# A change to a kernel

A Trainium2 kernel in Tile. Each change is traced through the code before it is run; then its result is given, and at the end why.

## The inputs

From the reference program:

~~~python
D_MODEL = 1024
BATCH = 1
SEQ = 1024
DEPTH = 1
GRID_W = 64
CTX_LEN = 256
FF_HALF = 2816
F_GROUPS = 4
F_GROUP_DIM = 128
F_WIDTH = F_GROUPS * F_GROUP_DIM
M_HEADS = 4
M_HEAD_DIM = 256
M_WIDTH = M_HEADS * M_HEAD_DIM
CONV_K = 3
CHUNK = 128
N_ADA = 9
EPS = 1e-6
COL_F = 0
COL_Q = COL_F + F_WIDTH
COL_K = COL_Q + M_WIDTH
COL_V = COL_K + M_WIDTH
COL_O = COL_V + M_WIDTH
COL_GATES = COL_O + M_WIDTH
COL_BR = COL_GATES + 4 * M_HEADS
IN_WIDTH = COL_BR + 2 * D_MODEL
kernel_name = "hybrid_fourier_mlstm_dit_layer"
_drawn_inputs = setup_inputs
def setup_inputs(seed: int = 0) -> dict:
    key = jax.random.key(seed)
    ks = jax.random.split(key, 20)
    nrm = lambda k, shape, s: jax.random.normal(k, shape, jnp.float32) * s
    D = D_MODEL
    b_in = nrm(ks[10], (DEPTH, IN_WIDTH), 0.02)
    f_bias = jnp.linspace(3.0, 6.0, M_HEADS, dtype=jnp.float32)
    b_in = b_in.at[:, COL_GATES + M_HEADS:COL_GATES + 2 * M_HEADS].add(f_bias)
    b_in = b_in.at[:, COL_GATES + 3 * M_HEADS:COL_GATES + 4 * M_HEADS].add(f_bias)
    return {
        "x": nrm(ks[0], (BATCH, SEQ, D), 1.0),
        "c": nrm(ks[1], (BATCH, D), 1.0),
        "ctx": nrm(ks[2], (BATCH, CTX_LEN, D), 1.0),
        "c_ctx": nrm(ks[3], (D,), 1.0),
        "w_ada": nrm(ks[4], (DEPTH, D, N_ADA * D), D ** -0.5),
        "b_ada": nrm(ks[5], (DEPTH, N_ADA * D), 0.02),
        "norm_g": 1.0 + nrm(ks[6], (DEPTH, 6, D), 0.05),
        "w13_a": nrm(ks[7], (DEPTH, D, 2 * FF_HALF), D ** -0.5),
        "w2_a": nrm(ks[8], (DEPTH, FF_HALF, D), FF_HALF ** -0.5),
        "w_in": nrm(ks[9], (DEPTH, D, IN_WIDTH), D ** -0.5),
        "b_in": b_in,
        "conv_w": nrm(ks[11], (DEPTH, CONV_K, 2 * M_WIDTH), CONV_K ** -0.5),
        "conv_b": nrm(ks[12], (DEPTH, 2 * M_WIDTH), 0.02),
        "head_g": 1.0 + nrm(ks[13], (DEPTH, M_WIDTH), 0.05),
        "w_four": nrm(ks[14], (DEPTH, F_WIDTH, D), F_WIDTH ** -0.5),
        "w_mproj": nrm(ks[15], (DEPTH, M_WIDTH, D), M_WIDTH ** -0.5),
        "w_out": nrm(ks[16], (DEPTH, D, D), D ** -0.5),
        "w13_b": nrm(ks[17], (DEPTH, D, 2 * FF_HALF), D ** -0.5),
        "w2_b": nrm(ks[18], (DEPTH, FF_HALF, D), FF_HALF ** -0.5),
    }
def setup_inputs(seed=0):
    import zlib
    import numpy as np
    out = dict(_drawn_inputs(seed))
    spreads = {}
    factors = {'ctx': 3.633, 'conv_b': 8.0, 'head_g': 3.81}
    for name, (base, spread) in spreads.items():
        noise = np.random.default_rng([zlib.crc32(name.encode()), seed]).standard_normal(out[name].shape)
        drawn = base * np.exp(spread * noise) if base else spread * noise
        out[name] = __import__('jax').numpy.asarray(drawn.astype(out[name].dtype))
    for name, factor in factors.items():
        out[name] = (out[name] * factor).astype(out[name].dtype)
    return out
~~~

## The kernel

This version passes the check below. Parts that the changes do not touch are left out, as marked.

~~~python
import math
from collections import deque
from contextlib import ExitStack
import numpy as np
import concourse.bass as bass
import concourse.tile as tile
from concourse import mybir
F32 = mybir.dt.float32
F32R = mybir.dt.float32r
AF = mybir.ActivationFunctionType
ALU = mybir.AluOpType
P = 128
D = 1024
ND = D // P
SEQ = 1024
CTX = 256
TB = 512
NB = SEQ // TB
FF = 2816
NF = FF // P
HEADS = 4
DH = 256
# ... lines 23 to 28 left out
class Kernel:
    def __init__(self, tc, es, a, out):
        self.tc, self.nc, self.a, self.out = tc, tc.nc, a, out
        pool = lambda name, **kw: es.enter_context(tc.tile_pool(name=name, bufs=1, **kw))
        self.sb = pool("sb")
        self.ps = pool("ps", space=bass.MemoryType.PSUM)
        self.dr = pool("dr", space=bass.MemoryType.DRAM)
        self.n = 0
        self.bg = deque()
        self.ahead = deque()
# ... lines 39 to 44 stand in the diff
        while self.deferred:
            self.deferred.popleft()[1]()
    def tick(self, part):
        for d in self.deferred:
# ... lines 49 to 54 stand in the diff
                next(self.bg[0])
                self.credit -= 1.0
            except StopIteration:
                self.bg.popleft()
    def drain(self):
        self.flush()
        while self.bg:
            for _ in self.bg.popleft():
                pass
            self.flush()
    def later(self, *gens, rate=1.0):
        self.bg.extend(gens)
        self.rate = rate
    def name(self, s):
        self.n += 1
        return f"{s}_{self.n}"
    def const(self, shape, name, dt=F32):
        return self.sb.tile(shape, dt, tag=name, name=name)
    SLOTS = {"u": 16, "g": 36, "st": 4, "m": 4, "o": 8, "t": 3, "b": 2, "rb": 2, "acc": 1, "ld": 2, "wa": 2}
    def slot(self, tag, dt=F32, shape=None):
        t = self.sb.tile([P, SLOT], dt, tag=tag, bufs=self.SLOTS[tag], name=self.name(tag))
        return t if shape is None else t[:, :shape]
    def s512(self, tag, dt=F32):
        return self.slot(tag, dt)[:, :TB]
    def mm(self):
# ... lines 80 to 87 stand in the diff
        return self.sb.tile(shape, dt, tag=name, bufs=bufs, name=self.name(name))
    def wload(self, srcs):
        raw = self.sb.tile([P, 1024], F32, tag="wr", bufs=3, name=self.name("wr"))
        a = srcs[0].shape[1]
        o = 0
        for x in srcs:
            b = x.shape[2]
            self.nc.sync.dma_start(raw[:, : a * sum(y.shape[2] for y in srcs)].rearrange(
                "p (a b) -> p a b", a=a)[:, :, o : o + b], x)
            o += b
        return raw
    def wunit(self, src):
        nc = self.nc
        srcs = src if isinstance(src, list) else [src]
        a = srcs[0].shape[1]
        bs = [x.shape[2] for x in srcs]
        raw = self.ahead.popleft() if self.ahead else self.wload(srcs)
        hi = self.sb.tile([P, 1024], F32R, tag="wh", bufs=3, name=self.name("wh"))
        lo = self.sb.tile([P, 1024], F32R, tag="wl", bufs=3, name=self.name("wl"))
        rv, hv, lv = (t[:, : a * sum(bs)].rearrange("p (a b) -> p a b", a=a) for t in (raw, hi, lo))
        nc.scalar.copy(hv, rv)
        nc.vector.tensor_tensor(lv, rv, hv.bitcast(F32), op=ALU.subtract)
        return hv, lv
    def split_act(self, hi, lo, src):
        self.nc.scalar.copy(hi, src)
        self.nc.vector.tensor_tensor(lo, src, hi.bitcast(F32), op=ALU.subtract)
    def mm3(self, out, st, mv, first, last):
        sh, sl = st
        mh, ml = mv
        mul = self.nc.tensor.matmul
        mul(out, sh, mh, start=first, stop=False)
        mul(out, sh, ml, start=False, stop=False)
        mul(out, sl, mh, start=False, stop=last)
    def setup(self):
# ... lines 122 to 134 left out
        def rows(parts, n, name, eng):
            t = self.s512("ld")
            r0 = 0
            for src in parts:
                src = src.rearrange("(r c) -> r c", c=P)
# ... lines 140 to 144 left out
            col = self.const([P, n], name)
# ... lines 146 to 150 left out
        self.sc = self.const([P, ND, 2], "sc")
        nc.scalar.activation(self.sc[:, :, 0], ca[:, 0:8], AF.Silu)
        nc.scalar.activation(self.sc[:, :, 1], ca[:, 8:16], AF.Silu)
        self.rows = rows
# ... lines 155 to 157 left out
    def setup_rest(self):
        nc, a = self.nc, self.a
        flat = lambda x: x.rearrange("a b -> (a b)")
        rows = self.rows
# ... lines 162 to 180 left out
    def ada_first(self):
        nc = self.nc
        w = self.a["w_ada"][0]
        for hf in range(2):
            for ch in (1, 0):
                c0 = ch * D + hf * TB
                pt = self.mm()
                for k in range(ND):
                    t = self.s512("g")
                    nc.sync.dma_start(t, w[k * P : (k + 1) * P, c0 : c0 + TB])
                    nc.tensor.matmul(pt[:2, :], self.sc[:, k, :], t, start=k == 0, stop=k == ND - 1)
                row = self.s512("t")
                nc.scalar.copy(row[:2, :], pt[:2, :])
                self.ada_cols(row, (0, 1), ch, hf)
            if hf == 0:
                w13 = self.a["w13_a"][0].rearrange("(k p) c -> p k c", p=P)
# ... lines 197 to 210 stand in the diff
                        if k == 0:
                            nc.vector.tensor_scalar_mul(acc[s], t, self.sc[:, k, s : s + 1])
                        else:
                            nc.vector.scalar_tensor_tensor(acc[s], t, self.sc[:, k, s : s + 1], acc[s],
                                                           op0=ALU.mult, op1=ALU.add)
# ... lines 216 to 227 stand in the diff
        nc = self.nc
        pc = self.aux()
        for d in range(4):
            nc.tensor.transpose(pc[:, 2 * d : 2 * d + 2], row[:2, d * P : (d + 1) * P], self.ident[:2, :2])
        j = slice(ch * 8 + hf * 4, ch * 8 + hf * 4 + 4)
        pv = pc[:, :8].rearrange("p (d s) -> p d s", s=2)
        for s in streams:
            nc.vector.tensor_tensor(self.ada[s][:, j], pv[:, :, s], self.b_ada[:, j], op=ALU.add)
    def pre(self, s, i, halves=(0, 1)):
        nc = self.nc
        key = ("pre", s, i)
        if key not in self.sgl:
            self.sgl[key] = self.const([P, ND], f"pre{s}{i}")
        t = self.sgl[key]
        ada, g = self.ada[s], self.norm_g
        o, n = 4 * halves[0], 4 * len(halves)
        nc.vector.scalar_tensor_tensor(
            t[:, o : o + n], ada[:, (3 * i + 1) * 8 + o : (3 * i + 1) * 8 + o + n], 1.0,
            g[:, 2 * i * 8 + o : 2 * i * 8 + o + n], op0=ALU.add, op1=ALU.mult)
        return t, ada[:, 3 * i * 8 : 3 * i * 8 + 8]
# ... lines 248 to 261 left out
    def rows_bcast(self, rstd, n):
        pt = self.aux()
        for j in range(n):
            self.nc.tensor.matmul(pt[:, j * P : (j + 1) * P], rstd[:, j : j + 1].to_broadcast([P, P]), self.ident,
                                  start=True, stop=True)
        return pt[:, : n * P]
    def sumsq(self, tiles, T, out, name=None):
        nc = self.nc
        acc = self.slot("acc")[:, :T]
        for d in range(ND):
            if d == 0:
                nc.scalar.activation(acc, tiles[d], AF.Square)
            else:
                sq = self.slot("b")[:, :T]
                nc.scalar.activation(sq, tiles[d], AF.Square)
                nc.vector.tensor_tensor(acc, acc, sq, op=ALU.add)
            yield
        n = T // P
        pt = self.aux()
        for j in range(n):
# ... lines 282 to 288 stand in the diff
        ssq = self.small([P, 16], "x_ssq")
        tiles = [self.slot("o")[:, :T] for _ in range(ND)] if keep else []
        for j0 in range(0, n, 2):
# ... lines 292 to 301 stand in the diff
            for d0 in range(0, ND, 2):
                pt = self.aux("qc" if d0 % 4 else "aux")
                for i in range(2):
                    for j in range(2):
                        o = i * 256 + j * P
                        c = ((d0 + i) % 4) * P
                        nc.tensor.transpose(pt[:, o : o + P], xs[j, d0 // 4][:, c : c + P], self.ident)
                pv = pt.rearrange("p (i t) -> p i t", i=2)
                tok = slice(j0 * P, (j0 + 2) * P)
                if keep:
# ... lines 312 to 318 stand in the diff
                yield
        tot = self.small([P, 16], "x_tot")
        sv = ssq[:, : 2 * n].rearrange("p (j h) -> p j h", h=2)
        nc.vector.tensor_tensor(tot[:, :n], sv[:, :, 0], sv[:, :, 1], op=ALU.add)
        out += [xT, self.rstd_of(tot[:, :n], n, D, f"rx_{name}"), tiles]
    def spill(self, scr, tiles):
        for d, t in enumerate(tiles):
            self.nc.sync.dma_start(scr[d * P : (d + 1) * P, :], t)
            yield
    def prenorm(self, tiles, rstd, T, s, i, u, stages=None):
        nc = self.nc
        hi, lo = u
        pt = self.rows_bcast(rstd[0], T // P)
        rb = self.slot("rb")[:, :T]
        nc.scalar.copy(rb, pt)
        if stages is None:
            sc, sh = self.pre(s, i)
        for d in range(ND):
            if stages is not None and d % 4 == 0:
                hf = next(stages)
                sc, sh = self.pre(s, i, (hf,))
# ... lines 340 to 343 left out
            nc.scalar.activation(hi[d], t, AF.Identity, bias=sh[:, d : d + 1])
            nc.vector.scalar_tensor_tensor(lo[d], t, sh[:, d : d + 1], hi[d].bitcast(F32),
                                           op0=ALU.add, op1=ALU.subtract)
    def reload(self, scr, T, c0=0):
        def f(d):
            t = self.slot("ld")[:, :T]
            self.nc.gpsimd.dma_start(t, scr[d * P : (d + 1) * P, c0 : c0 + T])
            return t
        return f
    def new_u(self, tag="u"):
# ... lines 354 to 380 stand in the diff
        for dp in range(ND // 2):
            pd = [self.mm(), self.mm()]
            for k0 in range(0, nk, 4):
                wh, wl = self.wunit(w[:, k0 : min(k0 + 4, nk), dp * 256 : (dp + 1) * 256])
# ... lines 385 to 393 stand in the diff
                res.append(o)
        return res
    def gain(self, s, i):
        if ("post", s, i) not in self.sgl:
            self.sgl["post", s, i] = self.post(s, i)
        return self.sgl["post", s, i]
    def residual(self, o, T, s, i, base, scr=None, c0=0, r=None, name=None):
# ... lines 401 to 405 left out
        sg = self.gain(s, i)
        pt = self.rows_bcast(q[0], T // P)
        rb = self.slot("rb")[:, :T]
# ... lines 409 to 418 left out
    def ffn_ctx_in(self, w13, uh, ul):
# ... lines 420 to 422 left out
        for c in range(6):
# ... lines 424 to 428 left out
            for k0 in range(0, ND, 2):
                cols = [h * FF + c * 512 for h in range(2)]
# ... lines 431 to 435 left out
                for h, src in enumerate(units):
                    ww = self.wunit(src)
# ... lines 438 to 445 left out
            for tt in range(2):
                pa = halves[0][tt][:, :wid]
                pb = halves[1][tt][:, :wid] if c < 5 else halves[0][tt][:, 256:512]
                sil = self.s512("t")
# ... lines 450 to 454 left out
    def ctx_turn(self, gt, n, g):
        nc = self.nc
        for f2 in range(n):
# ... lines 458 to 464 left out
            gh, gl = self.s512(tag, F32R), self.s512(tag, F32R)
# ... lines 466 to 468 left out
    def ffn_ctx_out(self, w2, g):
        nc = self.nc
        w = w2.rearrange("(k p) c -> p k c", p=P)
        pd = [[self.mm(), self.mm()], [self.mm(), self.mm()]]
        for k in range(NF):
            wh, wl = self.wunit(w[:, k : k + 1, :])
# ... lines 475 to 483 left out
        for tt in range(2):
            for h in range(2):
                o = self.s512("o")
                nc.vector.tensor_copy(o, pd[tt][h])
                junk = self.s512("b")
# ... lines 489 to 496 left out
        rstd = self.rstd_of(tot[:, :2], 2, D)
        for tt in range(2):
# ... lines 499 to 502 left out
        sg = self.gain(1, 0)
# ... lines 504 to 536 left out
        for tt in range(ntt):
            sinks(tt, ps[tt])
    def bias_row(self, col, tag="rb"):
# ... lines 540 to 544 left out
        def sink(tt, pt):
            c = base + tt
            for i in range(2):
                t = v[i][c // 2][:, (c % 2) * 257 : (c % 2) * 257 + 257]
                nc.vector.tensor_tensor(t[:, :256], pt[:, i * 256 : (i + 1) * 256], brow[:, i * 256 : (i + 1) * 256],
                                        op=ALU.add)
                nc.gpsimd.memset(t[:, 256:257], 1.0)
# ... lines 552 to 554 left out
        raw = self.sb.tile([P, 1024], F32, tag="wr", bufs=3, name=self.name("wr"))
        hi = self.sb.tile([P, 1024], F32R, tag="wh", bufs=3, name=self.name("wh"))
        lo = self.sb.tile([P, 1024], F32R, tag="wl", bufs=3, name=self.name("wl"))
        src = self.s512("b")[:, :P].rearrange("p (k c) -> p k c", k=ND)
# ... lines 559 to 567 left out
    def gate_rows(self, psums, T, m0, full, nm):
        nc = self.nc
        R = 36
        n = T // P
        NC = n * len(psums)
        sm = lambda k: self.const([R, k], self.name("gr"))
        dirs = ((slice(0, 4), 1), (slice(32, 36), -1))
        bl, cml, mm, mi, ml, dec = (self.small([R, 9], f"gr{i}", bufs=1) for i in range(6))
# ... lines 576 to 636 left out
        cols = self.const([P, nq, NC, 8], f"cols_{nm}")
# ... lines 638 to 676 left out
    def ctx_project(self, u):
        nc = self.nc
        uh, ul = u
# ... lines 680 to 684 left out
        gates = self.gate_rows([pg], CTX, None, False, "c")
# ... lines 686 to 710 left out
            def sink(tt, pt, raw=raw):
                raw[tt] = self.s512("u")
                nc.scalar.copy(raw[tt], pt)
# ... lines 714 to 722 left out
        self.drain()
    def ctx_states(self, heads, kt, va, gates):
        nc = self.nc
        cols, rs, db, mo = gates
# ... lines 727 to 730 left out
        C = None
        for n, (h, d, c) in enumerate(todo):
# ... lines 733 to 738 left out
            C = N
# ... lines 740 to 744 left out
        ww = self.wunit(w[:, :, col : col + P])
# ... lines 746 to 753 left out
        def sink(ps):
            for b in range(NB):
                t = self.s512("b")
                nc.scalar.activation(t, ps[b], AF.Tanh, bias=self.hp[:, pc : pc + 1], scale=0.5)
                nc.gpsimd.dma_start(scr[r * P : (r + 1) * P, b * TB : (b + 1) * TB], t)
# ... lines 759 to 762 left out
        def sink(ps):
            xs = [self.slot("wa") for _ in range(NB)]
            bias = self.prm[:, 72 + ct : 73 + ct]
            ev = lambda o, i: nc.scalar.activation(o, i, AF.Identity, bias=bias)
            nc.gpsimd.memset(xs[0][:, 0:1], 0.0)
            nc.gpsimd.memset(xs[1][:, TB + 1 : TB + 2], 0.0)
            ev(xs[0][:, 1 : TB + 1], ps[0])
            ev(xs[1][:, 1 : TB + 1], ps[1])
            nc.vector.tensor_copy(xs[1][:, 0:1], xs[0][:, TB : TB + 1])
            nc.vector.tensor_copy(xs[0][:, TB + 1 : TB + 2], xs[1][:, 1:2])
            for b in range(NB):
                self.conv(xs[b], TB, ct, outs[b])
        self.feat_major(C_Q + ct * P, u2, sink)
        return outs
    def mlstm_head(self, h, q, k, v, gates):
        nc = self.nc
        cols, rs, db, _ = gates
        at = lambda t, i, c: t[i][c // 4][:, (c % 4) * P : (c % 4 + 1) * P]
        col = lambda qn, c, d: cols[:, qn, c, d * 4 + h : d * 4 + h + 1]
        col2 = lambda qn, c: cols[:, qn, c, :].rearrange("p (d h) -> p d h", d=2)[:, :, h]
        st = []
# ... lines 784 to 813 left out
        def weights(c):
            A, B = self.s512("m"), self.s512("m")
# ... lines 816 to 841 left out
            dn, rd, sc = den[:, 4:6], den[:, 6:8], den[:, 8:10]
# ... lines 843 to 858 left out
        def values(c):
# ... lines 860 to 865 left out
            rstd = self.rstd_of(den[:, 10:11], 1, DH)
# ... lines 867 to 895 left out
    def fourier_cols(self, u2):
# ... lines 897 to 901 left out
        for b in range(NB):
            def sink(tt, pt):
                z = self.s512("g")
                nc.vector.tensor_tensor(z, pt, br, op=ALU.add)
                self.defer(lambda z=z, r0=b * TB + tt * P: turn(z, r0), 0.5 + 0.5 * tt)
# ... lines 907 to 915 left out
    def fourier_rest(self):
# ... lines 917 to 920 left out
        self.yf = self.scratch([4, P, 8, P], "yf")
        for j in range(8):
# ... lines 923 to 928 left out
            for g2 in range(2):
# ... lines 930 to 936 left out
                for i in range(2):
                    dst = Y[i].rearrange("p (g t) -> p g t", g=4)[:, 2 * g2 : 2 * g2 + 2, :]
                    (nc.scalar.copy if i else nc.vector.tensor_copy)(dst, pv[:, :, i, :])
            pt = self.mm()
            for i in range(2):
                nc.tensor.matmul(pt, kh[:, i * P : (i + 1) * P], Y[i], start=i == 0, stop=i == 1)
# ... lines 943 to 971 stand in the diff
        for d in range(ND):
            if d % 2 == 0:
                uf = self.wunit(wf[:, :, d * P : (d + 2) * P])
            pf, pm = self.mm(), self.mm()
            c = slice((d % 2) * P, (d % 2 + 1) * P)
            self.tick(2 / 3)
            for k in range(4):
                self.mm3(pf, (uf[0][:, k, c], uf[1][:, k, c]), yf[k], k == 0, k == 3)
            um = self.wunit(wm[:, :, d * P : (d + 1) * P])
# ... lines 981 to 987 stand in the diff
            nc.vector.scalar_tensor_tensor(tf, tf, 1.0, pf, op0=ALU.add, op1=ALU.mult)
            nc.vector.scalar_tensor_tensor(tm, tm, 1.0, pm, op0=ALU.add, op1=ALU.mult)
            nc.vector.tensor_tensor(tf, tf, tm, op=ALU.add)
            tag = "g" if d < 6 else "st"
            h, l = self.s512(tag, F32R), self.s512(tag, F32R)
# ... lines 993 to 999 stand in the diff
            for hf in range(2):
                pt = self.aux()
                for i in range(4):
                    nc.tensor.transpose(pt[:, i * P : (i + 1) * P], hs[hf * 4 + i][:, j * P : (j + 1) * P], self.ident)
                o = self.s512("t")
                (nc.scalar.copy if hf else nc.vector.tensor_copy)(o, pt)
                r = b * TB + j * P
                nc.gpsimd.dma_start(self.out[0, r : r + P, hf * TB : (hf + 1) * TB], o)
                yield
# ... lines 1009 to 1021 stand in the diff
    def final(self, w2, g, h2t, b):
        nc = self.nc
# ... lines 1024 to 1047 stand in the diff
                        c = slice(h * TB, (h + 1) * TB)
                        self.mm3(pd[tt][h], (g[k][0][:, s], g[k][1][:, s]), (wh[:, 0, c], wl[:, 0, c]),
                                 k == 0, k == NF - 1)
            for tt in range(2):
                ssq = self.small([P, 16], "x_ssq")
# ... lines 1053 to 1064 stand in the diff
        nc, a = self.nc, self.a
        w13, w2 = a["w13_a"][0], a["w2_a"][0]
        x = a["x"][0]
        block = lambda t, b: t[b * TB : (b + 1) * TB, :]
        ctx_u = lambda us: ([t[:, :CTX] for t in us], [t[:, CTX : 2 * CTX] for t in us])
        xl, xc = [[], []], []
        self.setup()
        for _ in self.load_x(block(x, 0), TB, "0", xl[0], keep=True):
            pass
        u = self.new_u()
# ... lines 1075 to 1106 stand in the diff
        self.later(self.ctx_residual(os, ssq, self.reload(xc[0], CTX), self.h1c, rc1), rate=2.0)
        gw = self.gate_weights()
        pg = [self.mm() for _ in range(NB)]
        for b in range(NB):
            for k in range(ND):
                self.mm3(pg[b][:100, :], (gw[0][:, k, :], gw[1][:, k, :]), (u2[b][0][k], u2[b][1][k]),
                         k == 0, k == ND - 1)
            t = self.s512("m")
            nc.scalar.copy(t[:100, :], pg[b][:100, :])
            pg[b] = t
        uc = ctx_u([self.slot("u", F32R) for _ in range(ND)])
        self.later(self.prenorm(self.reload(self.h1c, CTX), rc1, CTX, 1, 1, uc), rate=2.0)
        self.fourier_cols(u2)
        self.drain()
# ... lines 1121 to 1131 stand in the diff
                for b in range(NB):
                    self.tok_major(C_V + h * DH,
                                   lambda k, tt: (u2[b][0][k][:, tt * P : (tt + 1) * P],
                                                  u2[b][1][k][:, tt * P : (tt + 1) * P]),
                                   4, self.v_sink(v, NCH, b * 4, br))
            k = [self.qk_proj(8 + 2 * h + i, u2) for i in range(2)]
            q = [None, None]
            self.later(self.mlstm_head(h, q, k, v[h % 2], gates), rate=5.0)
            for i in range(2):
                q[i] = self.qk_proj(2 * h + i, u2)
            self.rate = 5.0
            if h == 0:
                self.fourier_rest()
# ... lines 1145 to 1175 stand in the diff
    def cs(n):
        i = np.arange(n)
        ph = 2.0 * np.pi * ((i[:, None] * i[None, :]) % n) / n
        return np.cos(ph), np.sin(ph)
# ... lines 1180 to 1212 left out
~~~

## The check

Each version is built for the chip and then run in the instruction-level simulator with its race detector on. The run must end, and the outputs must be finite and agree with the reference within bounds. A version can fail by a data race, a semaphore race, a deadlock, NaN or inf, wrong values, a read of memory that it has not written, or a refusal by the build. The simulator fills memory that was never written with NaN and refuses most reads of bytes that still belong to an earlier tile. Tile gives a tile its slot at its first write; tiles of one tag take their slots in the order in which the code first writes them, while other ready work may be reordered; a deadlock over slots is found when the kernel is built. The race detector takes semaphore waits and drains, with what follows from them, as order. Queue order serves between TensorE's matmuls and transposes, except in the row-tile case below; on another engine it does not order a compute instruction's write after an earlier compute instruction's read, whatever the distance. It also counts as data races, when nothing orders them, two engines on one PSUM bank and 32-partition quadrant, reads included; two matmuls from different row tiles of one tiling mode into one bank and quadrant; and two Pool instructions in which different Q7 cores both read or both write the same 16 partitions, the cores being counted from each operand's start partition. A wait on an engine's compute instruction covers its earlier compute instructions. Most reads of SBUF or PSUM bytes last written under another tensor's name are refused, padding included.

## Change 1, to the kernel above

~~~diff
--- before.py
+++ after.py
@@ -39,6 +39,7 @@
         self.deferred = deque()
         self.rate = 1.0
         self.credit = 0.0
+        self.side, self.side_rate, self.side_credit = None, 0.0, 0.0
     def defer(self, fn, parts=1.0):
         self.deferred.append([parts, fn])
     def flush(self):
@@ -49,6 +50,11 @@
             d[0] -= part
         while self.deferred and self.deferred[0][0] <= 0:
             self.deferred.popleft()[1]()
+        if self.side is not None:
+            self.side_credit += self.side_rate * part
+            while self.side_credit >= 1.0:
+                self.side_credit -= 1.0
+                next(self.side, None)
         self.credit = min(self.credit + self.rate * part, 8.0)
         while self.bg and self.credit >= 1.0:
             try:
@@ -80,8 +86,6 @@
         return self.ps.tile([P, TB], F32, tag="mm", bufs=4, name=self.name("mm"))
     def aux(self, tag="aux"):
         return self.ps.tile([P, TB], F32, tag=tag, bufs=2, name=self.name(tag))
-    def gslot(self, f):
-        return self.s512("g" if f < 18 else "st" if f < 20 else "m", F32R)
     def scratch(self, shape, name):
         return self.dr.tile(shape, F32, tag=name, name=name)
     def small(self, shape, name, bufs=2, dt=F32):
@@ -197,14 +201,14 @@
                 for col in (0, FF, P):
                     self.ahead.append(self.wload([w13[:, :, col : col + P]]))
             yield hf
-    def ada_rest(self, streams, chunks):
+    def ada_rest(self, streams, chunks, tags=("wa", "u", "u", "b")):
         nc = self.nc
         w = self.a["w_ada"][0]
         for ch in chunks:
             for hf in range(2):
-                acc = {s: self.s512("o") for s in streams}
+                acc = {s: self.s512(tags[1]) for s in streams}
                 for k in range(ND):
-                    t = self.s512("wa")
+                    t = self.s512(tags[0])
                     nc.sync.dma_start(t, w[k * P : (k + 1) * P, ch * D + hf * TB : ch * D + (hf + 1) * TB])
                     yield
                     for s in streams:
@@ -216,12 +220,12 @@
                 yield
                 pr = self.aux()
                 for s in streams:
-                    ah, al = self.s512("o", F32R), self.s512("o", F32R)
+                    ah, al = self.s512(tags[2], F32R), self.s512(tags[2], F32R)
                     self.split_act(ah, al, acc[s])
                     for i, part in enumerate((ah, al)):
                         nc.tensor.matmul(pr[:2, :], self.sel[:, s, :], part, start=s == streams[0] and i == 0,
                                          stop=s == streams[-1] and i == 1)
-                row = self.s512("b")
+                row = self.s512(tags[3])
                 nc.scalar.copy(row[:2, :], pr[:2, :])
                 self.ada_cols(row, streams, ch, hf)
     def ada_cols(self, row, streams, ch, hf):
@@ -282,7 +286,7 @@
             nc.tensor.matmul(pt[:, j : j + 1], acc[:, j * P : (j + 1) * P], self.ones, start=True, stop=True)
         out.append(self.rstd_of(pt[:, :n], n, D, name))
         yield
-    def load_x(self, src, T, name, out, keep=False):
+    def load_x(self, src, T, name, out, keep=False, tag="o"):
         nc = self.nc
         n = T // P
         xT = self.scratch([D, T], f"xT_{name}")
@@ -292,10 +296,10 @@
             xs = {}
             for j in range(2):
                 for hf in range(2):
-                    x = xs[j, hf] = self.s512("g" if keep else "o")
+                    x = xs[j, hf] = self.s512("g" if keep else tag)
                     r = (j0 + j) * P
                     nc.sync.dma_start(x, src[r : r + P, hf * TB : (hf + 1) * TB])
-                    junk = self.s512("b")
+                    junk = self.s512("b" if tag == "o" else tag)
                     q = 2 * (j0 + j) + hf
                     nc.scalar.activation(junk, x, AF.Square, accum_out=ssq[:, q : q + 1])
                 yield
@@ -312,7 +316,7 @@
                     for i in range(2):
                         nc.scalar.copy(tiles[d0 + i][:, tok], pv[:, i, :])
                 else:
-                    o = self.s512("o")
+                    o = self.s512(tag)
                     nc.scalar.copy(o, pt)
                     nc.gpsimd.dma_start(xT[d0 * P : (d0 + 2) * P, tok].rearrange("(i p) t -> p i t", p=P),
                                         o.rearrange("p (i t) -> p i t", i=2))
@@ -354,27 +358,203 @@
         hs = [self.s512(tag, F32R) for _ in range(ND)]
         ls = [self.s512(tag, F32R) for _ in range(ND)]
         return hs, ls
-    def ffn_in(self, w13, uh, ul):
+    NP = NF // 2
+    def operands(self, tiles, rstd, u, s, i, out):
+        nc = self.nc
+        uh, ul = u
+        pt = self.rows_bcast(rstd[0], TB // P)
+        rb = self.s512("rb")
+        nc.scalar.copy(rb, pt)
+        sc, sh = self.pre(s, i)
+        out[1], out[2] = (uh[:4], ul[:4]), (uh[4:], ul[4:])
+        for n in (6, 5, 7, 4, 3):
+            out[n] = ([], [])
+        for k in range(4):
+            pair = {6: "g", 5: "g", 7: "g", 4: "g", 3: "g" if k < 2 else "st"}
+            new = {}
+            for n in (6, 5, 7, 4, 3):
+                new[n] = hi, lo = self.s512(pair[n], F32R), self.s512(pair[n], F32R)
+                out[n][0].append(hi)
+                out[n][1].append(lo)
+            x1, x2 = tiles(k), tiles(k + 4)
+            u1, u2, s1 = self.s512("b"), self.s512("wa"), self.s512("b")
+            yield
+            nc.gpsimd.tensor_tensor(u1, uh[k].bitcast(F32), ul[k].bitcast(F32), op=ALU.add)
+            nc.gpsimd.tensor_tensor(u2, uh[k + 4].bitcast(F32), ul[k + 4].bitcast(F32), op=ALU.add)
+            a, b = sh[:, k : k + 1], sh[:, k + 4 : k + 5]
+            nc.vector.scalar_tensor_tensor(x1, x1, sc[:, k : k + 1], rb, op0=ALU.mult, op1=ALU.mult)
+            nc.scalar.activation(x1, x1, AF.Identity, bias=a)
+            nc.vector.scalar_tensor_tensor(x2, x2, sc[:, k + 4 : k + 5], rb, op0=ALU.mult, op1=ALU.mult)
+            yield
+            nc.vector.scalar_tensor_tensor(s1, x2, b, x1, op0=ALU.add, op1=ALU.add)
+            hi, lo = new[4]
+            nc.scalar.activation(hi, x2, AF.Identity, bias=b)
+            nc.vector.scalar_tensor_tensor(lo, x2, b, hi.bitcast(F32), op0=ALU.add, op1=ALU.subtract)
+            nc.vector.tensor_tensor(x1, u1, x1, op=ALU.subtract)
+            yield
+            nc.vector.tensor_tensor(u1, s1, u1, op=ALU.subtract)
+            nc.vector.tensor_tensor(u2, u2, u1, op=ALU.subtract)
+            for n, t in ((6, u1), (5, s1), (7, x1), (3, u2)):
+                self.split_act(*new[n], t)
+                yield
+    def glu(self, p, g, gate, gs, j, b):
+        f = p + j * self.NP
+        self.nc.vector.tensor_tensor(gate, g, gate, op=ALU.mult)
+        self.nc.gpsimd.dma_start(gs[f * P : (f + 1) * P, b * TB : (b + 1) * TB], gate)
+    def pair_weights(self, w, q, n0, W, p1s):
+        nc = self.nc
+        p, h = q // 2, q % 2
+        col = h * FF + p * P
+        cols = (col, col + self.NP * P)
+        if q % 2 == 0:
+            raw = [self.wload([w[:, :, c : c + P]]) for c in cols]
+            b11, b21, b12, b22 = (raw[i][:, o : o + TB] for i in range(2) for o in (0, TB))
+        else:
+            raw = [[self.s512(tag) for _ in range(2)] for tag in ("b", "ld")]
+            for c, r in zip(cols, raw):
+                for t, k in zip(r, (0, 4)):
+                    nc.sync.dma_start(t.rearrange("p (k c) -> p k c", c=P), w[:, k : k + 4, c : c + P])
+            (b11, b21), (b12, b22) = raw
+        if p < n0:
+            W["p1"] = self.s512("rb")
+            nc.sync.dma_start(W["p1"], p1s[q])
+        yield "raw"
+        unit = lambda tag: self.sb.tile([P, 1024], F32R, tag=tag, bufs=3, name=self.name(tag))
+        new = lambda: (self.s512("o", F32R), self.s512("o", F32R))
+        if p >= n0:
+            hi, lo = unit("wh"), unit("wl")
+            for n, b in ((1, b11), (2, b21)):
+                c = slice((n - 1) * TB, n * TB)
+                W[n] = hi[:, c], lo[:, c]
+                if q % 2:
+                    self.split_act(*W[n], b)
+            if q % 2 == 0:
+                self.split_act(hi, lo, raw[0])
+        t3, t2 = self.s512("wa"), self.s512("wa")
+        nc.vector.tensor_tensor(t3, b22, b12, op=ALU.subtract)
+        nc.vector.tensor_tensor(t2, t3, b11, op=ALU.add)
+        yield 1
+        W[6] = new()
+        self.split_act(*W[6], t2)
+        yield 6
+        W[7] = new()
+        self.split_act(*W[7], t3)
+        yield 7
+        W[4] = new()
+        nc.vector.tensor_tensor(b21, b21, t2, op=ALU.subtract)
+        self.split_act(*W[4], b21)
+        yield 4
+        W[5] = new()
+        nc.vector.tensor_tensor(b12, b12, b11, op=ALU.subtract)
+        self.split_act(*W[5], b12)
+        yield 5
+        W[3] = unit("wh")[:, :TB], unit("wl")[:, :TB]
+        self.split_act(*W[3], b22)
+        yield 3
+    def pair_products(self, q, n0, W, U, gs, gates):
+        nc = self.nc
+        p, h = q // 2, q % 2
+        def product(n):
+            wh, wl = W[n]
+            acc = self.mm()
+            for k in range(4):
+                self.tick(1 / 8)
+                c = slice(k * P, (k + 1) * P)
+                self.mm3(acc, (wh[:, c], wl[:, c]), (U[n][0][k], U[n][1][k]), k == 0, k == 3)
+            return acc
+        def sink(t, j, b):
+            if h == 0:
+                gates[j, b] = self.s512("m")
+                nc.scalar.activation(gates[j, b], t, AF.Silu)
+            else:
+                self.glu(p, t, gates.pop((j, b)), gs, j, b)
+        add = lambda o, x, y: nc.vector.tensor_tensor(o, x, y, op=ALU.add)
+        if p >= n0:
+            p1 = self.s512("t")
+            nc.scalar.copy(p1, product(1))
+            yield 1
+        else:
+            p1 = W["p1"]
+        u2 = self.s512("t")
+        add(u2, product(6), p1)
+        yield 6
+        if p >= n0:
+            add(p1, product(2), p1)
+            sink(p1, 0, 0)
+            yield 2
+        u3 = self.s512("t")
+        add(u3, product(7), u2)
+        yield 7
+        t = self.s512("t")
+        add(t, product(4), u3)
+        sink(t, 0, 1)
+        yield 4
+        p5 = product(5)
+        add(u3, p5, u3)
+        add(u2, p5, u2)
+        sink(u3, 1, 1)
+        yield 5
+        add(u2, product(3), u2)
+        sink(u2, 1, 0)
+        yield 3
+    def ffn_in(self, w13, n0, first, U, gs):
         nc = self.nc
         w = w13.rearrange("(k p) c -> p k c", p=P)
-        g = []
-        for f in range(NF):
-            ab = []
-            for col in (f * P, FF + f * P):
-                ww = self.wunit(w[:, :, col : col + P])
-                pt = self.mm()
-                for k in range(ND):
-                    self.tick(1 / 8)
-                    self.mm3(pt, (ww[0][:, k, :], ww[1][:, k, :]), (uh[k], ul[k]), k == 0, k == ND - 1)
-                ab.append(pt)
-            sil = self.s512("t")
-            nc.scalar.activation(sil, ab[0], AF.Silu)
-            nc.vector.tensor_tensor(sil, ab[1], sil, op=ALU.mult)
-            gh, gl = self.gslot(f), self.gslot(f)
-            self.split_act(gh, gl, sil)
-            g.append((gh, gl))
-        return g
-    def proj_out(self, w2, g):
+        p1s = self.scratch([2 * n0, P, TB], self.name("p1s"))
+        N = 2 * self.NP
+        W, gates = [{} for _ in range(N)], {}
+        prep = [self.pair_weights(w, q, n0, W[q], p1s) for q in range(N)]
+        prod = [self.pair_products(q, n0, W[q], U, gs, gates) for q in range(N)]
+        upto = lambda q, stage: q < N and next(x for x in prep[q] if x == stage)
+        for p in range(n0):
+            if p == n0 - 1:
+                self.drain()
+            ws = [self.wunit(w[:, :, c : c + P]) for c in (p * P, FF + p * P)]
+            if p == n0 - 1:
+                upto(0, "raw")
+                upto(0, 3)
+                upto(1, "raw")
+            p1 = []
+            for o in (0, 4):
+                for h in range(2):
+                    pt = self.mm()
+                    for k in range(o, o + 4):
+                        self.tick(1 / 8)
+                        self.mm3(pt, (ws[h][0][:, k, :], ws[h][1][:, k, :]), (first[0][k], first[1][k]),
+                                 k == o, k == o + 3)
+                    if o == 0:
+                        t = self.s512("t")
+                        nc.scalar.copy(t, pt)
+                        nc.gpsimd.dma_start(p1s[2 * p + h], t)
+                        p1.append(t)
+                    elif h == 0:
+                        gate = self.s512("m")
+                        nc.vector.tensor_tensor(gate, pt, p1[0], op=ALU.add)
+                        nc.scalar.activation(gate, gate, AF.Silu)
+                    else:
+                        nc.vector.tensor_tensor(pt, pt, p1[1], op=ALU.add)
+                        self.glu(p, pt, gate, gs, 0, 0)
+        for q in range(N):
+            upto(q + 2, "raw")
+            upto(q + 1, 1)
+            if q == N - 1:
+                yield
+            for n in prod[q]:
+                if n not in (1, 2):
+                    upto(q + 1, n)
+                if q == N - 1 and n in (6, 7, 4):
+                    yield
+    def g_loader(self, gs, b):
+        early = ("b", "ld", "wa", "rb") if b == 0 else ("st", "st", "m", "m")
+        def f(g):
+            k = len(g)
+            raw = self.wload([gs[k * P : (k + 2) * P, b * TB : (b + 1) * TB].rearrange("(a p) c -> p a c", p=P)])
+            for i in range(2):
+                tag = early[k + i] if k < 4 else "g"
+                g.append((self.s512(tag, F32R), self.s512(tag, F32R)))
+                self.split_act(*g[-1], raw[:, i * TB : (i + 1) * TB])
+        return f
+    def proj_out(self, w2, g, load=None, then=None, g2=None):
         w = w2.rearrange("(k p) c -> p k c", p=P)
         nk = w.shape[1]
         res = []
@@ -385,9 +565,14 @@
                 for kk in range(wh.shape[1]):
                     k = k0 + kk
                     self.tick(1 / 4)
+                    if load is not None and k % 2 == 0 and len(g) < nk:
+                        load(g)
                     for j in range(2):
                         c = slice(j * P, (j + 1) * P)
                         self.mm3(pd[j], (wh[:, kk, c], wl[:, kk, c]), g[k], k == 0, k == nk - 1)
+                    if then is not None and dp == ND // 2 - 1:
+                        if k in (0, 1) or k > 4 and k % 2:
+                            then(g2)
             for j in range(2):
                 o = self.s512("o")
                 self.nc.scalar.copy(o, pd[j])
@@ -943,29 +1128,34 @@
             o = self.s512("b")
             nc.scalar.copy(o, pt)
             nc.gpsimd.dma_start(self.yf[:, :, j, :].rearrange("g p t -> p g t"), o.rearrange("p (g t) -> p g t", g=4))
-    def merge(self, b):
-        nc, a = self.nc, self.a
-        yf, hm = [], []
+    def merge_in(self, b, tags, out):
+        nc = self.nc
+        yf, hm = out
         c0 = b * TB
         for g in range(4):
             t = self.s512("ld")
             src = self.yf[g].rearrange("p j (r c) -> p j r c", c=8)[:, :, b * 8 : (b + 1) * 8, :]
             nc.gpsimd.dma_start(t.rearrange("p (j r c) -> p j r c", j=8, r=8), src)
             tv = t.rearrange("p (j r c) -> p r j c", j=8, r=8)
-            h, l = self.s512("g", F32R), self.s512("g", F32R)
+            h, l = self.s512(tags[g], F32R), self.s512(tags[g], F32R)
             v = lambda x: x.rearrange("p (r j c) -> p r j c", r=8, j=8)
             nc.scalar.copy(v(h), tv)
             nc.vector.tensor_tensor(v(l), tv, v(h).bitcast(F32), op=ALU.subtract)
             yf.append((h, l))
+            yield
         for d in range(ND):
             rows = slice(d * P, (d + 1) * P)
             t, o = self.s512("ld"), self.s512("wa")
             nc.gpsimd.dma_start(t, self.hn[rows, c0 : c0 + TB])
             nc.gpsimd.dma_start(o, self.th_o[rows, c0 : c0 + TB])
             nc.vector.scalar_tensor_tensor(t, o, 1.0, t, op0=ALU.add, op1=ALU.mult)
-            h, l = self.s512("g", F32R), self.s512("g", F32R)
+            h, l = self.s512(tags[4 + d], F32R), self.s512(tags[4 + d], F32R)
             self.split_act(h, l, t)
             hm.append((h, l))
+            yield
+    def merge(self, b, yf, hm):
+        nc, a = self.nc, self.a
+        c0 = b * TB
         y = []
         wf = a["w_four"][0].rearrange("(k p) c -> p k c", p=P)
         wm = a["w_mproj"][0].rearrange("(k p) c -> p k c", p=P)
@@ -981,7 +1171,7 @@
             for k in range(ND):
                 self.tick(1 / 10)
                 self.mm3(pm, (um[0][:, k, :], um[1][:, k, :]), hm[k], k == 0, k == ND - 1)
-            tf, tm = self.s512("wa"), self.s512("wa")
+            tf, tm = self.s512("t"), self.s512("wa")
             rows = slice(d * P, (d + 1) * P)
             nc.gpsimd.dma_start(tf, self.th_f[rows, c0 : c0 + TB])
             nc.gpsimd.dma_start(tm, self.th_m[rows, c0 : c0 + TB])
@@ -993,7 +1183,7 @@
             nc.scalar.activation(h, tf, AF.Copy, scale=0.5)
             nc.vector.scalar_tensor_tensor(l, tf, 0.5, h.bitcast(F32), op0=ALU.mult, op1=ALU.subtract)
             y.append((h, l))
-        return self.proj_out(a["w_out"][0], y)
+        return y
     def store_out(self, hs, b):
         nc = self.nc
         for j in range(TB // P):
@@ -1009,13 +1199,13 @@
     def to_tokens(self, scr, b, dst):
         nc = self.nc
         for d in range(ND):
-            t = self.s512("ld")
+            t = self.s512("u")
             nc.gpsimd.dma_start(t, scr[d * P : (d + 1) * P, b * TB : (b + 1) * TB])
             yield
             pt = self.aux("qc")
             for j in range(4):
                 nc.tensor.transpose(pt[:, j * P : (j + 1) * P], t[:, j * P : (j + 1) * P], self.ident)
-            o = self.s512("b")
+            o = self.s512("u")
             nc.scalar.copy(o, pt)
             nc.gpsimd.dma_start(dst[:, d * P : (d + 1) * P].rearrange("(j p) c -> p j c", p=P),
                                 o.rearrange("p (j c) -> p j c", j=4))
@@ -1024,24 +1214,27 @@
         w = w2.rearrange("(k p) c -> p k c", p=P)
         sg = self.gain(0, 2)
         rows = []
-        for h in range(2):
-            pt = self.rows_bcast(sg[:, 4 * h : 4 * h + 4], 4)
-            rows.append(self.s512("rb"))
-            nc.scalar.copy(rows[h], pt)
         for pair in range(2):
             if pair == 0:
                 pd = [[self.mm(), self.mm()], [self.mm(), self.mm()]]
             else:
                 pd = [[self.aux(), self.aux()], [self.aux("qc"), self.aux("qc")]]
             base = []
-            for tt in range(2):
-                r = (2 * pair + tt) * P
-                for h in range(2):
-                    t = self.s512("o")
-                    nc.sync.dma_start(t, h2t[r : r + P, h * TB : (h + 1) * TB])
-                    base.append(t)
             for k in range(NF):
                 wh, wl = self.wunit(w[:, k : k + 1, :])
+                self.tick(1)
+                if k == 17:
+                    self.drain()
+                    for tt in range(2):
+                        r = (2 * pair + tt) * P
+                        for h in range(2):
+                            t = self.s512("o")
+                            nc.sync.dma_start(t, h2t[r : r + P, h * TB : (h + 1) * TB])
+                            base.append(t)
+                    for h in range(2 if pair == 0 else 0):
+                        pt = self.rows_bcast(sg[:, 4 * h : 4 * h + 4], 4)
+                        rows.append(self.s512("rb"))
+                        nc.scalar.copy(rows[h], pt)
                 for tt in range(2):
                     s = slice((2 * pair + tt) * P, (2 * pair + tt + 1) * P)
                     for h in range(2):
@@ -1053,12 +1246,15 @@
                 for h in range(2):
                     junk = self.s512("b")
                     nc.scalar.activation(junk, pd[tt][h], AF.Square, accum_out=ssq[:, h : h + 1])
+                ts = []
+                for h in range(2):
+                    t = self.s512("t" if tt else "m")
+                    nc.vector.tensor_tensor(t, pd[tt][h], rows[h], op=ALU.mult)
+                    ts.append(t)
                 nc.vector.tensor_tensor(ssq[:, 2:3], ssq[:, 0:1], ssq[:, 1:2], op=ALU.add)
                 rstd = self.rstd_of(ssq[:, 2:3], 1, D)
-                for h in range(2):
-                    t = self.s512("t")
-                    nc.vector.scalar_tensor_tensor(t, pd[tt][h], rstd, rows[h], op0=ALU.mult, op1=ALU.mult)
-                    (nc.gpsimd if h else nc.vector).tensor_tensor(t, t, base[2 * tt + h], op=ALU.add)
+                for h, t in enumerate(ts):
+                    nc.vector.scalar_tensor_tensor(t, t, rstd, base[2 * tt + h], op0=ALU.mult, op1=ALU.add)
                     r = b * TB + (2 * pair + tt) * P
                     nc.sync.dma_start(self.out[0, r : r + P, h * TB : (h + 1) * TB], t)
     def run(self):
@@ -1075,32 +1271,40 @@
         for _ in self.prenorm(lambda d: xl[0][2][d], xl[0][1:], TB, 0, 0, u, self.ada_first()):
             pass
         self.setup_rest()
-        self.later(self.spill(xl[0][0], xl[0][2]), self.load_x(block(x, 1), TB, "1", xl[1]), self.ada_rest([0, 1], [2]),
-                   self.load_x(a["ctx"][0], CTX, "c", xc), rate=1.5)
+        U = {}
+        def second():
+            yield from self.operands(self.reload(xl[1][0], TB), xl[1][1:], u, 0, 0, U)
+        self.later(self.spill(xl[0][0], xl[0][2]), self.load_x(block(x, 1), TB, "1", xl[1]),
+                   second(), rate=5.0)
         self.credit = -10.0
         self.h1c = self.scratch([D, CTX], "h1c")
         self.h1 = self.scratch([D, SEQ], "h1")
+        gs = self.scratch([FF, SEQ], "gs")
         rc1, r1 = [], [[], []]
+        g = [[], []]
+        load = [self.g_loader(gs, b) for b in range(NB)]
+        for _ in self.ffn_in(w13, 9, u, U, gs):
+            load[0](g[0])
+            load[0](g[0])
+        self.later(self.load_x(a["ctx"][0], CTX, "c", xc, tag="u"), self.ada_rest([0, 1], [2, 3], "uuuu"),
+                   rate=2.2)
         for b in range(NB):
-            g = self.ffn_in(w13, *u)
-            self.drain()
             if b == 0:
-                u = self.new_u()
-                self.later(self.prenorm(self.reload(xl[1][0], TB), xl[1][1:], TB, 0, 0, u), rate=0.5)
+                o = self.proj_out(w2, g[0], load[0], load[1], g[1])
             else:
-                uc = ctx_u([self.slot("u", F32R) for _ in range(ND)])
-                self.later(self.prenorm(self.reload(xc[0], CTX), xc[1:], CTX, 1, 0, uc), rate=0.5)
-            o = self.proj_out(w2, g)
+                o = self.proj_out(w2, g[1])
             self.drain()
             self.later(self.residual(o, TB, 0, 0, self.reload(xl[b][0], TB), self.h1, b * TB, r1[b], f"r1_{b}"),
-                       rate=2.0)
+                       rate=1.5)
             if b == 0:
-                self.later(self.ada_rest([0, 1], [3, 4]), self.ada_rest([0], [5, 6, 7, 8]), rate=3.0)
+                uc = ctx_u([self.slot("u", F32R) for _ in range(ND)])
+                self.later(self.prenorm(self.reload(xc[0], CTX), xc[1:], CTX, 1, 0, uc),
+                           self.ada_rest([0, 1], [4]), rate=3.0)
         u2 = []
         def enter(b):
             u2.append(self.new_u("g"))
             yield from self.prenorm(self.reload(self.h1, TB, b * TB), r1[b], TB, 0, 1, u2[b])
-        self.later(enter(0), enter(1), rate=1.0)
+        self.later(enter(0), enter(1), rate=1.3)
         g = self.ffn_ctx_in(w13, *uc)
         os, ssq = self.ffn_ctx_out(w2, g)
         self.drain()
@@ -1121,11 +1325,15 @@
         self.ctx_project(uc)
         gates = self.gate_rows(pg, TB, self.m0, True, "l")
         self.hn = self.scratch([D, SEQ], "hn")
+        xm = [([], []), ([], [])]
         self.th_o, self.th_f, self.th_m = (self.scratch([D, SEQ], f"th_{i}") for i in "ofm")
         fill = [(col, pc, scr, r) for col, pc, scr in ((C_O, 88, self.th_o), (C_BR, 96, self.th_f),
                                                        (C_BR + D, 104, self.th_m)) for r in range(ND)]
         v = None
+        self.side_rate = 3.0
         for h in range(HEADS):
+            if h == 1:
+                self.side = self.ada_rest([0], [5, 6, 7, 8], ("ld", "acc", "rb", "b"))
             if h % 2 == 0:
                 v = [[self.slot("u") for _ in range(4)] for _ in range(2)]
                 br = self.bias_row(C_V + h * DH)
@@ -1145,31 +1353,40 @@
             for col, pc, scr, r in fill[h * 6 : h * 6 + 6]:
                 self.gate_proj(col + r * P, pc + r, scr, r, u2)
             self.drain()
+            if h == HEADS - 1:
+                for _ in self.merge_in(0, "u" * 8 + "g" * 4, xm[0]):
+                    pass
+        for _ in self.side:
+            pass
+        self.side = None
         self.h2 = self.scratch([D, SEQ], "h2")
         r2 = [[], []]
-        nxt = None
+        U, g, gs = {}, [[], []], self.scratch([FF, SEQ], "gs2")
+        load = [self.g_loader(gs, b) for b in range(NB)]
         for b in range(NB):
-            o = self.merge(b)
+            y = self.merge(b, *xm[b])
+            self.drain()
+            if b == 0:
+                self.later(self.merge_in(1, "g" * 12, xm[1]), rate=2.0)
+            o = self.proj_out(a["w_out"][0], y)
             self.drain()
             self.later(self.residual(o, TB, 0, 1, self.reload(self.h1, TB, b * TB), self.h2, b * TB, r2[b], f"r2_{b}"),
                        rate=2.0)
             if b == 0:
-                nxt = self.new_u()
-                self.later(self.prenorm(self.reload(self.h2, TB), r2[0], TB, 0, 2, nxt), rate=2.0)
+                u = self.new_u()
+                self.later(self.prenorm(self.reload(self.h2, TB), r2[0], TB, 0, 2, u), rate=2.0)
+            else:
+                self.later(self.operands(self.reload(self.h2, TB, TB), r2[1], u, 0, 2, U), rate=5.0)
         w13, w2 = a["w13_b"][0], a["w2_b"][0]
-        for b in range(NB):
-            g = self.ffn_in(w13, *nxt)
-            self.drain()
-            if b == 1:
-                self.final(w2, g, h2t, b)
-                break
-            nxt = self.new_u()
-            self.later(self.prenorm(self.reload(self.h2, TB, TB), r2[1], TB, 0, 2, nxt), rate=0.5)
-            o = self.proj_out(w2, g)
-            self.drain()
-            h2t = self.scratch([TB, D], "h2t")
-            self.later(self.residual(o, TB, 0, 2, self.reload(self.h2, TB)), self.store_out(o, b),
-                       self.to_tokens(self.h2, 1, h2t), rate=1.0)
+        for _ in self.ffn_in(w13, 9, u, U, gs):
+            load[0](g[0])
+            load[0](g[0])
+        h2t = self.scratch([TB, D], "h2t")
+        self.later(self.to_tokens(self.h2, 1, h2t), rate=1.0)
+        o = self.proj_out(w2, g[0], load[0], load[1], g[1])
+        self.drain()
+        self.later(self.residual(o, TB, 0, 2, self.reload(self.h2, TB)), self.store_out(o, 0), rate=3.0)
+        self.final(w2, g[1], h2t, 1)
 _INS = ["x", "c", "ctx", "c_ctx", "w_ada", "b_ada", "norm_g", "w13_a", "w2_a", "w_in", "b_in", "conv_w", "conv_b",
         "head_g", "w_four", "w_mproj", "w_out", "w13_b", "w2_b"]
 def constants():
~~~

### Trace

1. Diff in order.
- `__init__`, `tick`: a second generator `side`, with its own credit.
- `gslot` removed.
- `ada_rest` takes tags; `load_x` takes a tag.
- New `operands`, `glu`, `pair_weights`, `pair_products`: seven products in place of eight. `ffn_in` spills to `gs` in DRAM.
- `g_loader`, and `proj_out` with `load`/`then`.
- `merge` split into `merge_in` and `merge`, with `tf` on tag `t`.
- `to_tokens` on `u`.
- `final`: late base loads, `m`/`t` tags, a drain at k=17.
- `run` reordered.

2. Is the algebra right? A11=`uh[:4]`, A12=`uh[4:]`, A21=x1, A22=x2. `operands` gives S1=x1+x2 (n=5), S2=S1−A11 (6), A11−A21 (7), A22 (4), A12−S2 (3). The weights are T3=B22−B12 (7), T2=T3+B11 (6), B21−T2 (4), B12−B11 (5), B22 (3). Then U2=P1+P6 and U3=U2+P7. U3+P4 goes to `sink(t,0,1)`, U3+P5 to `(1,1)`, U2+P5+P3 to `(1,0)`, P1+P2 to `(0,0)`. These are Winograd's formulas with T4's sign folded in. `b21` is overwritten only after W[2] has been split from it, and `b12` only after `t3` has read it. The bias enters x1 once, by the activation, and x2 once in `s1` and once in W4's operand. Correct.

3. Is every row of `gs` written? f=p+11j. For p<9 the first pass writes (j=0,b=0), and the other three come from `sink`. For p=9,10 `if p >= n0` writes (0,0). All 22 by 2 blocks are covered. `p1s[q]` for q=0..17 is written at `p1s[2 * p + h]` before the q loop reads q≥2; q=0 and 1 are requested at p=8, after p=0 wrote them. q=16 and 17 are written in p=8 and read from q=14 on.

4. Generator stages: `upto(0,"raw")`, `upto(0,3)`, `upto(1,"raw")`; at q=0 `upto(2,"raw")`, `upto(1,1)`, then 6,7,4,5,3 in the order `pair_weights` yields. The generator expression does not close the list's generator. At q=21 `q < N` stops it. No StopIteration arises.

5. Slots inside `ffn_in`.
- `o` (8): W6, W7, W4, W5 fill it; W6 of q+1 is made after product 6 of q.
- `wh`/`wl` (3): at p=8 two wunits and W3 of q=0; for q≥18, W1/2 and W3 of q plus W1/2 of q+1, and W3 of q+1 comes after W1/2 of q is spent.
- `t` (3): p1 and u2, then p1 is finished before u3, then t. Three at most.
- `m` (4): four gates for p≥9, popped by odd q.
- `rb` (2): at q the request for q+2 is a third while q's p1 is live. Does that lock? Its DMA waits for `add(u2, product(6), p1)` of q, which needs W6 already prepared, a `t` slot and PSUM. Other ready work may go first, so there is no cycle.
- `g`: 4·8+4=36, `st` 4, as `operands` takes them.

6. Loading g for block 0. Yields come before q=21 and after 6, 7, 4; each loads four f. f=0..3 go to `b`,`ld`,`wa`,`rb`, two slots each, whose users in q=21's preparation are already traced. f=4..7 need eight `g`, which U[6] has just freed; f=8..11 take U[7]'s, f=12..15 U[4]'s. f=10 is written at yield 2, before yield 7. The last six come in `proj_out` at k=0,2,4 into the twelve left: 36 exactly. While `b`,`ld`,`wa`,`rb` are held, the background is `load_x(..., tag="u")`, whose junk is `u`, and `ada_rest` with "uuuu"; in the second half it is `to_tokens`, now on `u`. Nothing there needs the held tags.

7. Block 1: `then` runs at dp=3 for k=0,1,5,7,...,21, eleven calls, 22 tiles. f0,f1 in `st`, f2,f3 in `m`; at k=5 f4,f5 take the four `g` that g[0][4] and [5] have just released. Later calls repeat this up to k=21.

8. `proj_out` for b=1 writes `o` while `residual` of b=0 still holds eight. By the end of dp=0 only part of its steps have been traced. The copy from `pd` waits, and dp=2 waits for those mm banks. Residual's remaining instructions use aux, `acc`, `ld`, `rb`, `b` and small tiles, and depend on none of `pd`; tag order in those is not held by proj. Residual's omitted lines could add a use, but the printed ones close no loop.

9. Ordering of modulation chunks. `gain(0,0)` needs chunk 2, drained after the first `proj_out`. `pre(0,1)` needs 3 and 4, drained in b=1. 5 to 8 come from `side`, exhausted by `for _ in self.side` before `merge`. `ada_rest` never ticks, so no re-entry. `xl[1][1:]` is evaluated inside `second()`, after `load_x` filled it.

10. Side tags: `acc` 1 for one stream, `rb` for ah and al. At h=2 `br` also holds `rb`; al then waits for the v sinks, which need mm banks and `u` slots. The lines of `mlstm_head` left out could hold `ld`, `acc` or `rb`; not visible.

11. `merge_in(0)`: 16 `u` and 8 `g`. v's last reader was drained; u2's last readers are the gate projections just traced. During the first `w_out`, y takes 12 `g` and `merge_in(1)` 24: 36. In merge(1), y's 12 reuse the earlier y's; `st` is alike. `new_u()` takes `u` after xm[0] is spent.

12. `final`: pair 0's tt=0 results go to `m`, held by g[1][2] and [3] until pair 1's k=2,3. Does pair 1 wait on pair 0? Its banks are aux and qc, freed by `self.drain()` at k=17 of pair 0 and by the row copies; its weights rotate freely, and its base loads come at k=17 into the other four `o`. So pair 1 reaches k=3 and releases `m`. No cycle, given that a waiting tile does not stop other ready work.

13. Legality: each vector instruction has at most one PSUM input (`pt` with `p1[1]`, `pd` with `rows`). In-place PSUM writes are fp32. The Pool adds read SBUF only, all from partition 0. The Trainium skill bars Pool and DMA from PSUM; no new line does either.

14. Weighing: no printed fault stands. The riskiest new accesses are the `m` tiles of pair 0 in `final`, closed by `pd = [[self.aux(), self.aux()], [self.aux("qc"), self.aux("qc")]]`, and the `o` tiles of step 8. If either closed a cycle the build would report deadlock; that is the chief residual risk. The forecast is a pass.

Verdict before the run: it passes the check (chance of passing: 73 in 100).

### Result

The version passed the check.

## Why change 1 passed

A near version deadlocked:

~~~text
DeadlockException: Deadlock detected!
Tile gr0_2061_9135 (needed by I-9141, InstMemset from kernel.py::767) is waiting for a slot of tag 'gr0' of pool 'sb' (bufs=1); all of that tag's slots are held by gr0_1875_8442.
Tile gr1_2062_9136 (needed by I-9142, InstMemset from kernel.py::767) is waiting for a slot of tag 'gr1' of pool 'sb' (bufs=1); all of that tag's slots are held by gr1_1876_8443.
Tile gr2_2063_9137 (needed by I-9143, InstMemset from kernel.py::767) is waiting for a slot of tag 'gr2' of pool 'sb' (bufs=1); all of that tag's slots are held by gr2_1877_8444.
[cut]
~~~

From that version to this one (the hunks that bear on the fault; 2 others are left out):

~~~diff
--- before.py
+++ after.py
@@ -87,7 +87,4 @@
     def aux(self, tag="aux"):
         return self.ps.tile([P, TB], F32, tag=tag, bufs=2, name=self.name(tag))
-    def gslot(self, f, b):
-        early = ("b", "ld", "wa", "rb") if b == 0 else ("st", "st", "m", "m")
-        return self.s512(early[f] if f < 4 else "g", F32R)
     def scratch(self, shape, name):
         return self.dr.tile(shape, F32, tag=name, name=name)
@@ -551,10 +546,12 @@
                     yield
     def g_loader(self, gs, b):
-        def f(k):
-            hi, lo = self.gslot(k, b), self.gslot(k, b)
-            raw = lo.bitcast(F32)
-            self.nc.gpsimd.dma_start(raw, gs[k * P : (k + 1) * P, b * TB : (b + 1) * TB])
-            self.split_act(hi, lo, raw)
-            return hi, lo
+        early = ("b", "ld", "wa", "rb") if b == 0 else ("st", "st", "m", "m")
+        def f(g):
+            k = len(g)
+            raw = self.wload([gs[k * P : (k + 2) * P, b * TB : (b + 1) * TB].rearrange("(a p) c -> p a c", p=P)])
+            for i in range(2):
+                tag = early[k + i] if k < 4 else "g"
+                g.append((self.s512(tag, F32R), self.s512(tag, F32R)))
+                self.split_act(*g[-1], raw[:, i * TB : (i + 1) * TB])
         return f
     def proj_out(self, w2, g, load=None, then=None, g2=None):
@@ -1290,5 +1285,6 @@
         load = [self.g_loader(gs, b) for b in range(NB)]
         for _ in self.ffn_in(w13, 9, u, U, gs):
-            g[0] += [load[0](k) for k in range(4)]
+            load[0](g[0])
+            load[0](g[0])
         self.later(self.load_x(a["ctx"][0], CTX, "c", xc, tag="u"), self.ada_rest([0, 1], [2, 3], "uuuu"),
                    rate=2.2)
@@ -1384,5 +1380,6 @@
         w13, w2 = a["w13_b"][0], a["w2_b"][0]
         for _ in self.ffn_in(w13, 9, u, U, gs):
-            g[0] += [load[0](k) for k in range(4)]
+            load[0](g[0])
+            load[0](g[0])
         h2t = self.scratch([TB, D], "h2t")
         self.later(self.to_tokens(self.h2, 1, h2t), rate=1.0)
~~~

The easiest place to break is the early loading of g. `ffn_in` yields four times (once before the last q, then after products 6, 7 and 4), and each time the caller must load the next four row blocks. Here `load[0](g[0])` runs twice per yield and the loader takes `k = len(g)`, two blocks a call: f=0..3 into `b`, `ld`, `wa`, `rb`, then f=4..15 into `g`.

The near version called `load[0](k) for k in range(4)` at every yield. Its second yield asked again for rows 0 to 3 in those four tags, two slots each, all held by g[0][0] to g[0][3]. `proj_out` reads every g in each of its four dp passes, so g[0][0] is released only in dp=3, while dp=0 already needs g[0][4], which waits for that slot. The slots form a cycle.

The printed part of the message names only `gr0` to `gr2`, held by an earlier set of the same tags. These are likely victims further on; the lines that would name `b` or `ld` are cut. The rule, that a slot is freed only after its tile's last use (here a read), is the builder's; the reuse comes from the code.

In the near version even a slot to spare would have put rows 0 to 3 where f=4 belongs (not run).

On a chip. No chip run of this version is shown, and a pass in the simulator leaves that open.

The trace in hindsight. Step 6 decided it: it counted four blocks per yield, f=0..3 in the early tags, f=4..15 in `g`, and the last six at k=0, 2, 4. Recounted, 24 + 12 = 36 `g` slots, which agrees with `SLOTS`. Step 7's eleven calls also recount: k=0, 1 and nine odd k from 5 to 21, two blocks each, 22 in all.

One step has a harmless slip: step 9 has chunk 3 drained in b=1, but `self.ada_rest([0, 1], [2, 3], "uuuu")` is queued before the first `proj_out` and drained after it, together with chunk 2; only chunk 4 waits for the drain in b=1. Steps 8 and 10 leaned on left-out lines of `residual` and `mlstm_head`; the pass settles for the build that those tags close no cycle. It likewise settles the `m` doubt of step 12. The trace did not single out `k = len(g)` as the riskiest line, but its count depends on it.

To carry over. When a generator's yields trigger loads into fixed slots, run each yield by hand and check that the index advances: a repeated index asks again for slots whose tiles are read until the end of the consumer's loop.
